# A change to a kernel

A Trainium2 kernel in Tile. Each change is traced through the code before it is run; then its result is given, and at the end why.

## The inputs

From the reference program:

~~~python
D_MODEL = 1024
BATCH = 1
SEQ = 256
DEPTH = 2
GRID_W = 64
CTX_LEN = 256
N_EVEN = (DEPTH + 1) // 2
N_ODD = DEPTH // 2
RMS_EPS = 1e-6
HEAD_DIM = 64
CONV_CH = D_MODEL // 2
CONV_K = 3
ATT_Q_HEADS = (D_MODEL // 2) // HEAD_DIM
ATT_KV_HEADS = ATT_Q_HEADS // 4
ATT_GROUP = ATT_Q_HEADS // ATT_KV_HEADS
ATT_Q_DIM = ATT_Q_HEADS * HEAD_DIM
ATT_KV_DIM = ATT_KV_HEADS * HEAD_DIM
IN_SPLITS = (CONV_CH, 2 * CONV_CH, 3 * CONV_CH, 3 * CONV_CH + ATT_Q_DIM, 3 * CONV_CH + ATT_Q_DIM + ATT_KV_DIM)
IN_PROJ_DIM = 3 * CONV_CH + ATT_Q_DIM + 2 * ATT_KV_DIM
Q_BLOCK = 128
ATT_SCALE = HEAD_DIM ** -0.5
ROPE_THETA = 10000.0
ROPE_AXIS_DIM = HEAD_DIM // 2
RWKV_HEAD = 64
RWKV_HEADS = D_MODEL // RWKV_HEAD
DECAY_LORA = 64
ICLR_LORA = 64
GATE_LORA = 128
GN_EPS = 64e-5
L2_EPS = 1e-12
PEER_HEADS = 8
PEER_NKEYS = 128
PEER_EXPERTS = PEER_NKEYS * PEER_NKEYS
PEER_TOPK = 16
PEER_QDIM = 256
PEER_HALF = PEER_QDIM // 2
PEER_CHUNK = 128
~~~

The reference program's inputs, by name, type and shape:

~~~text
x: float32 [1, 256, 1024]
c: float32 [1, 1024]
ctx: float32 [1, 256, 1024]
c_ctx: float32 [1024]
ada_w: float32 [2, 1024, 6144]
ada_b: float32 [2, 6144]
norm1_g: float32 [2, 1024]
norm2_g: float32 [2, 1024]
ev_w_in: float32 [1, 1024, 2304]
ev_conv_w: float32 [1, 3, 512]
ev_q_gain: float32 [1, 64]
ev_k_gain: float32 [1, 64]
ev_w_out: float32 [1, 1024, 1024]
od_mu: float32 [1, 6, 1024]
od_w_r: float32 [1, 1024, 1024]
od_w_k: float32 [1, 1024, 1024]
od_w_v: float32 [1, 1024, 1024]
od_w_o: float32 [1, 1024, 1024]
od_g1: float32 [1, 1024, 128]
od_g2: float32 [1, 128, 1024]
od_k_k: float32 [1, 1024]
od_k_a: float32 [1, 1024]
od_r_k: float32 [1, 16, 64]
od_w0: float32 [1, 2, 1024]
od_w1: float32 [1, 2, 1024, 64]
od_w2: float32 [1, 2, 64, 1024]
od_a0: float32 [1, 2, 1024]
od_a1: float32 [1, 2, 1024, 64]
od_a2: float32 [1, 2, 64, 1024]
od_gn_w: float32 [1, 1024]
od_gn_b: float32 [1, 1024]
peer_wq: float32 [2, 1024, 2048]
peer_keys: float32 [2, 8, 2, 128, 128]
peer_u: float32 [2, 16384, 1024]
peer_v: float32 [2, 16384, 1024]
~~~

## The kernel

This version passes the check below. Parts that the changes do not touch are left out, as marked.

~~~python
import numpy as np
from contextlib import ExitStack
import concourse.bass as bass
import concourse.tile as tile
from concourse import mybir
F32 = mybir.dt.float32
F32R = mybir.dt.float32r
F16 = mybir.dt.float16
F8 = mybir.dt.float8e4
U32 = mybir.dt.uint32
AF = mybir.ActivationFunctionType
ALU = mybir.AluOpType
AX = mybir.AxisListType
PSUM = bass.MemoryType.PSUM
D = 1024
# ... lines 16 to 18 left out
def make_consts():
# ... lines 20 to 28 left out
    tok = np.arange(256)
    inv = (np.float32(10000.0) ** (-np.arange(0, 32, 2, dtype=np.float32) / np.float32(32))).astype(np.float32)
    row, col = (tok // 64).astype(np.float32), (tok % 64).astype(np.float32)
# ... lines 32 to 50 left out
    where, at = {}, 0
# ... lines 52 to 58 left out
class TopK:
    def __init__(self, k, pool, name):
        self.k, self.pl, self.name = k, pool, name
# ... lines 62 to 64 left out
    def keys(self, hd, b, sc):
        V = self.k.V
        for c in range(2):
            M, X = self.M[:, b, 2 * hd + c], self.X[:, b, 2 * hd + c]
            s2 = self.pl.tile([128, 128], F32, name="s2", bufs=2)
            V.max(M[:, 0:8], sc[:, c])
            V.max_index(X[:, 0:8], M[:, 0:8], sc[:, c])
            V.match_replace(s2, M[:, 0:8], sc[:, c], -3e38)
            V.max(M[:, 8:16], s2)
            V.max_index(X[:, 8:16], M[:, 8:16], s2)
    def pair(self, q):
        k = self.k
        V = k.V
        def tile(shape, dt, name):
            return self.pl.tile([128] + shape, dt, name=name)
# ... lines 80 to 123 left out
            p1 = tile([16, 16, 4], F16, "pr")
# ... lines 125 to 140 left out
        g2 = tile([16, 16, 4], F16, "ge")
# ... lines 142 to 150 left out
    def finish(self, it):
        k = self.k
        for b in range(2):
# ... lines 154 to 158 left out
            k.Y.dma_start(it[:, :, 128 * b:128 * b + 128], iT)
R2 = [slice(0, 64), slice(64, 128)]
def do(gen):
    while True:
        try:
            next(gen)
        except StopIteration as e:
            return e.value
# ... lines 167 to 188 stand in the diff
        self.dsel = k.cst[f"dsel{kn}"]
    def twin(self):
        other = object.__new__(type(self))
        other.__dict__.update(self.__dict__)
        return other
    def at(self, tag):
        return dict(tag=tag) if self.lean else {}
    def load(self, k0):
        k, st, kn, dr, pl, I = self.k, self.st, self.kn, self.dr, self.pl, self.k.I
        Y = k.Y
        self.k0 = k0
        ks, fs = slice(k0, k0 + kn), slice(128 * k0, 128 * (k0 + kn))
        tk = slice(256 * st, 256 * st + 256)
        self.kT = pl.tile([128, kn, 256], F32, name="kT")
        Y.dma_start(self.kT, dr["k"][:, ks, tk])
        if st:
            self.rT = pl.tile([128, kn, 256], F32, name="rT")
            Y.dma_start(self.rT, dr["r"][:, ks, tk])
        self.w2 = pl.tile([128, 128 * kn], F32, name="w2")
        self.a2 = pl.tile([128, 128 * kn], F32, name="a2")
        Y.dma_start(self.w2, I["od_w2"][0].rearrange("d l n -> (d l) n")[:, fs])
        Y.dma_start(self.a2, I["od_a2"][0].rearrange("d l n -> (d l) n")[:, fs])
    def keys(self):
        k, kn, pl, k0 = self.k, self.kn, self.pl, self.k0
        V, S, P, T = k.V, k.S, k.P, k.T
        self.kk = pl.tile([128, kn, 256], F32, name="kk")
        sq = pl.tile([128, 2 * kn, 256], F32, name="sq", tag="lvw") if self.lean else pl.tile([128, kn, 256], F32, name="sq", tag="th")
        for j in range(kn):
            S.activation(self.kk[:, j], self.kT[:, j], AF.Copy, scale=self.cols["k_k"][:, k0 + j:k0 + j + 1])
            S.activation(sq[:, j], self.kk[:, j], AF.Square)
        yield
        p = k.mm()
        for j in range(kn):
            for b in range(2):
                o = 2 * (kn * b + j)
                T.matmul(p[:, o:o + 2], lhsT=sq[:, j, 128 * b:128 * b + 128], rhs=k.cst["half"], start=True, stop=True)
        n = 4 * kn
        rs = pl.tile([128, 2, n], F32, name="rs")
        V.tensor_scalar(rs[:, 0], p[:, 0:n], L2_EPS, None, op0=ALU.add)
        P.tensor_tensor(rs[:, 1], rs[:, 0], k.mhalf[:, :n], ALU.pow)
        rw = pl.tile([128, 2, kn, 2, 64], F32, name="rw", tag="tmp" if self.lean else "cum")
        S.activation(rw.rearrange("p b k h j -> p (b k h) j"), rs[:, 1, :, None].to_broadcast([128, n, 64]), AF.Copy, scale=0.5)
        yield
        yield
        p = k.mm()
        for j in range(kn):
            for b in range(2):
                T.transpose(p[:, 256 * j + 128 * b:256 * j + 128 * b + 128], rw[:, b, j].rearrange("p h j -> p (h j)"), k.ident)
        kkf = self.kk.rearrange("p k n -> p (k n)")
        V.tensor_mul(kkf, kkf, p[:, :256 * kn])
# ... lines 239 to 252 stand in the diff
    def prep_all(self, d):
        k, st, kn, nz, A, pl = self.k, self.st, self.kn, self.nz, self.A, self.pl
# ... lines 255 to 262 stand in the diff
            th, ta = tha[:, 0], tha[:, 1]
        else:
            th = pl.tile([128, kn, 256], F32, name="th")
            ta = pl.tile([128, kn, 256], F32, name="ta")
        for j in range(kn):
            p = k.mm()
            f = slice(128 * j, 128 * j + 128)
            r, dd = (R2[d], 0) if self.lean else (slice(0, 128), d)
            T.matmul(p[:, 0:256], lhsT=self.w2[r, f], rhs=self.lwa[r, dd, 0], start=True, stop=True)
            T.matmul(p[:, 256:512], lhsT=self.a2[r, f], rhs=self.lwa[r, dd, 1], start=True, stop=True)
            ck = slice(k0 + j, k0 + j + 1)
            S.activation(th[:, j], p[:, 0:256], AF.Tanh, bias=cols["w0"][:, d, ck], scale=0.5)
            S.activation(ta[:, j], p[:, 256:512], AF.Tanh, bias=cols["a0"][:, d, ck], scale=0.5)
        thf = th.rearrange("p k n -> p (k n)")
        V.tensor_scalar(thf, thf, 1.0, None, op0=ALU.add)
        if self.lean:
            ck = pl.tile([128, 2, kn, 256], F32, name="ck", tag="lvw")
# ... lines 280 to 291 left out
        px = pl.tile([128, kn, 4, 64], F32, name="pdx", tag="tmp" if self.lean else "th").rearrange("p k c t -> p (k c) t")
# ... lines 293 to 299 left out
        self.px[d] = px
# ... lines 301 to 306 left out
        S.activation(cf, cf, AF.Exp, scale=0.5 * KAPPA)
        bk = pl.tile([128, kn, 4, 2, 64], F32, name="bk")
# ... lines 309 to 314 left out
        V.scalar_tensor_tensor(ta, ta, 1.0, self.kk, op0=ALU.add, op1=ALU.mult)
        V.tensor_mul(b8[:, :, 0], ta.rearrange("p k (c t) -> p (k c) t", t=64), c8)
        self.ks[d], self.bk[d] = kd, bk
    def prep_z(self, d):
        k8 = self.kk.rearrange("p k (c t) -> p (k c) t", t=64)
        px = self.px[d]
        self.z_set(d, 0, lambda z, r: self.k.V.scalar_tensor_tensor(z, k8[r], -2.0, px[r], op0=ALU.mult, op1=ALU.mult))
# ... lines 322 to 327 left out
    def blocks(self, d):
        k, st, kn, nz, A, pl = self.k, self.st, self.kn, self.nz, self.A, self.pl
        V, S, P, T = k.V, k.S, k.P, k.T
        U = self.units
        b8 = self.bk[d].rearrange("p k c m s -> p (k c) m s")
        AM = self.AM[d] = A.tile([128, 2, kn, 4, nz, 64], F32, name=f"AM{d}")
# ... lines 334 to 347 left out
        tok = self.tok[d] = A.tile([128, kn, 4, 128], F32, name=f"tok{d}")
# ... lines 349 to 355 left out
        for hh in range(2):
# ... lines 357 to 359 left out
    def bonus_sum(self):
        k, kn = self.k, self.kn
        ks = self.ks
        k.P.tensor_tensor(ks[0], ks[0], ks[1], ALU.add)
        p = k.mm()
        for j in range(kn):
            ck = slice(self.k0 + j, self.k0 + j + 1)
            k.V.scalar_tensor_tensor(ks[0][:, j], self.rT[:, j], self.cols["r_k"][:, ck], ks[0][:, j], op0=ALU.mult, op1=ALU.mult)
            for c in range(4):
                for r in R2:
                    k.T.matmul(p[r, kn * c + j:kn * c + j + 1], lhsT=ks[0][r, j, 64 * c:64 * c + 64], rhs=k.ones[r, 0:1],
                               start=True, stop=True)
        self.bonus = self.A.tile([128, 4, kn], F32, name="bonus")
        k.V.tensor_copy(self.bonus.rearrange("p c k -> p (c k)"), p[:, 0:4 * kn])
    def solve_begin(self):
        k, U = self.k, self.U
        V = k.V
        X = self.X = U.tile([128, 16, 2, 16], F32, name="X", tag="X0")
        V.transpose(X.rearrange("p t b s -> p (t b s)"), self.Ac.rearrange("p t u -> p (t u)"))
        L = self.L = U.tile([128, 16, 2, 16], F32, name="L", tag="X1")
        V.tensor_scalar(L, X, self.dsel[:, 0:1], None, op0=ALU.mult)
        for b in range(2):
            V.scalar_tensor_tensor(L[:, :, b], X[:, :, b].rearrange("p t s -> p s t"), self.dsel[:, 1:2], L[:, :, b],
                                   op0=ALU.mult, op1=ALU.add)
# ... lines 384 to 390 stand in the diff
    def solve_end(self):
        V, TT = self.k.V, self.TT
        self.X0 = self.U.tile([128, 16, 32], F32, name="X0", tag="X0")
        self.X1 = self.U.tile([128, 16, 32], F32, name="X1", tag="X1")
        V.transpose(self.X0.rearrange("p t (b c) -> p t b c", b=2), TT.rearrange("p b c t -> p t b c"))
        V.transpose(self.X1.rearrange("p t (b c) -> p t b c", b=2), TT.rearrange("p b c t -> p c b t"))
    def levels(self, d):
        k, U = self.k, self.units
# ... lines 399 to 405 stand in the diff
                            k.cst["blk"][:, None, :, None].to_broadcast(sh), ALU.mult)
        az = self.AM[d].rearrange("p h k c a t -> p h (k c) a t")
        def prod(lhs, rhs):
            p = k.mm()
            for u in range(U):
                for r in R2:
# ... lines 412 to 418 stand in the diff
            return x
        x = coupling(0)
# ... lines 421 to 427 stand in the diff
                yield
            yield
            n = 16 << lv
            def half(a, late):
                a = a.rearrange("p u (q e n) -> p u q e n", e=2, n=n)
                return a[:, :, :, 1 if late else 0]
            for dst, lhs, rhs, late in ((r16, w, r16, d == 0), (t16, r16, w, d == 1))[:2 - lv]:
                o = half(dst, late)
                V.tensor_add(o, o, half(prod(lhs, rhs), late))
            yield
    def rows(self, hh):
        return R2[hh]
    def tri(self, d, hh, j, c, a):
        return self.AM[d][:, hh, j, c, a]
    def zop(self, d, hh, j, c, a):
        return self.z[d][R2[hh], j, c, a]
# ... lines 444 to 455 stand in the diff
        heads = [(d, j, hh, R2[hh]) for d in range(2) for j in range(kn) for hh in range(2)]
        def at(p, d, j, r):
            o = 64 * (kn * d + j)
            return p[r, o:o + 64]
        def f4(p):
            return p[:, :N].rearrange("p (d k n) -> p d k n", d=2, k=kn)
        def tile(name):
            return pl.tile([128, 2, kn, 64], F32, name=name, bufs=2 if name == "state" else None)
        rhs = self.ps()
        for d, j, hh, r in heads:
            T.matmul(at(rhs, d, j, r), lhsT=self.tri(d, hh, j, cs[d], 0), rhs=self.UV[d][:, cs[d], j, hh],
                     start=d + j == 0, stop=S0 is None and d + j == kn)
        if S0 is not None:
            for d, j, hh, r in heads:
                T.matmul(at(rhs, d, j, r), lhsT=self.zop(d, hh, j, cs[d], 0), rhs=S0[self.rows(hh), d, j], start=False, stop=d + j == kn)
        rsb = self.right_side(f4(rhs))
        yield
        pu = self.ps()
        for d, j, hh, r in heads:
            T.matmul(at(pu, d, j, r), lhsT=self.rop(d, hh, 4 * j + cs[d]), rhs=rsb(d, hh, j), start=True, stop=True)
        for d in range(2):
            for hh in range(2):
                e = S.copy if hh == 0 else V.tensor_copy
                e(self.UV[d][R2[0], cs[d], :, hh], pu[R2[hh], 64 * kn * d:64 * kn * (d + 1)].rearrange("p (k n) -> p k n", k=kn))
        yield
        Sn = None
        if not last:
            pS = self.ps()
            for d, j, hh, r in heads:
                T.matmul(at(pS, d, j, r), lhsT=self.tok[d][:, j, cs[d], 64 * hh:64 * hh + 64], rhs=self.UV[d][:, cs[d], j, hh],
# ... lines 486 to 488 left out
            if S0 is not None:
                ts = Sn if self.lean else tile("ts")
                V.tensor_add(ts, S0, src)
                src = ts
# ... lines 493 to 499 stand in the diff
            for d, j, hh, r in heads:
                T.matmul(at(py, d, j, r), lhsT=self.tri(d, hh, j, cs[d], 1), rhs=self.UV[d][:, cs[d], j, hh], start=False, stop=d + j == kn)
# ... lines 502 to 505 left out
            else:
                V.tensor_add(yi, yi, f4(py))
# ... lines 508 to 514 stand in the diff
        sh4 = [128, 4, kn, 64]
        vh = pl.tile([128, 4, kn, 64], F32, name="vh", bufs=1)
        for hh in range(2):
            for j in range(kn):
                f = 128 * (self.k0 + j) + 64 * hh
                Y.dma_start(vh[R2[hh], :, j], self.dr["v"][:, 4:8, f:f + 64])
        gw = pl.tile([128, 2, kn, 64], F32, name="gnw", bufs=1)
        for i, nm in enumerate(("od_gn_w", "od_gn_b")):
            src = I[nm]
            for hh in range(2):
                Y.dma_start(gw[R2[hh], i], bass.AP(tensor=src.tensor, offset=src.offset + 128 * self.k0 + 64 * hh,
# ... lines 526 to 545 left out
        for c in range(4):
            for j in range(kn):
                for r in R2:
                    T.matmul(pv[r, j, c], lhsT=yc4[r, c, j], rhs=k.ident[r, r], start=True, stop=True)
        o = pl.tile([128, kn, 256], F32, name="yo", tag="tmp", bufs=1)
# ... lines 551 to 574 stand in the diff
            op(z[R2[hh], :, a, hh], R2[hh])
    def rows(self, hh):
        return slice(0, 128)
    def tri(self, d, hh, j, c, a):
        return self.AM[d][:, j, c, a, hh]
    def zop(self, d, hh, j, c, a):
        return self.z[d][:, j, c, a, hh]
    def rop(self, d, hh, u):
        return self.R[d][:, u, hh]
    def right_side(self, p):
        t = self.padded(2)
        for hh in range(2):
            (self.k.S.copy if hh == 0 else self.k.V.tensor_copy)(t[R2[hh], :, hh], p[R2[hh]].rearrange("p d k n -> p (d k) n"))
        return lambda d, hh, j: t[:, self.kn * d + j, hh]
    def blocks(self, d):
        k, st, kn, nz, A, pl = self.k, self.st, self.kn, self.nz, self.A, self.pl
        V, S, P, T = k.V, k.S, k.P, k.T
        U = self.units
        b8 = self.bk[d].rearrange("p k c m s -> p (k c) m s")
        z = self.z[d].rearrange("p k c a h t -> p (k c) a h t")
        AM = self.AM[d] = A.tile([128, kn, 4, nz, 2, 64], F32, name=f"AM{d}")
        n = 128 * nz
        per = min(512 // n, U)
        af = AM.rearrange("p k c a h t -> p (k c) (a h t)")
        zf = z.rearrange("p u a h t -> p u (a h t)")
        for q in range(U // per):
            p = k.mm()
            pv = p[:, :per * n].rearrange("p (u n) -> p u n", n=n)
# ... lines 603 to 608 stand in the diff
            p = k.mm()
# ... lines 610 to 615 stand in the diff
                            k.cst["blk"][R2[0], None, :, None].to_broadcast([64, U, 4, 16]), ALU.mult)
        V.tensor_reduce(self.Ac[:, :, U * d:U * d + U], tmp.rearrange("p u b t -> p t u b"), axis=AX.X, op=ALU.add)
    def levels(self, d):
        k, U = self.k, self.units
        V, S, P, T = k.V, k.S, k.P, k.T
        r16 = self.R[d] = self.Rz[d]
        t16 = self.padded(1)
        for dst, src, e in ((r16, (self.X0, self.X1)[d], V), (t16, (self.X1, self.X0)[d], P)):
            for hh in range(2):
                sh = [64, U, 4, 16]
                e.tensor_tensor(dst[R2[hh], :, hh].rearrange("p k (b t) -> p k b t", b=4),
                                src[R2[hh], :, U * d:U * d + U].rearrange("p t k -> p k t")[:, :, None, :].to_broadcast(sh),
                                k.cst["blk"][R2[hh], None, :, None].to_broadcast(sh), ALU.mult)
        az = self.AM[d].rearrange("p k c a h t -> p (k c) a h t")
        def prod(lhs, rhs):
            out = []
            for q in range(U // 4):
# ... lines 633 to 636 left out
                out.append(p)
            return out
        def coupling(lv):
            x = self.padded(0)
            for hh in range(2):
                P.tensor_tensor(x[R2[hh], :, hh], az[R2[0], :, 0, hh], k.cst[f"lm{lv + 1}"][R2[0], None, :].to_broadcast([64, U, 64]), ALU.mult)
            return x
        x = coupling(0)
# ... lines 645 to 651 stand in the diff
                x = coupling(1)
# ... lines 653 to 655 left out
            def half(a, late):
                a = a.rearrange("p u (q e n) -> p u q e n", e=2, n=n)
                return a[:, :, :, 1 if late else 0]
            for dst, lhs, rhs, late in ((r16, w, r16, d == 0), (t16, r16, w, d == 1))[:2 - lv]:
                for q, p in enumerate(prod(lhs, rhs)):
                    o = half(dst[:, 4 * q:4 * q + 4].rearrange("p u h n -> p u (h n)"), late)
                    V.tensor_add(o, o, half(p.rearrange("p (u n) -> p u n", u=4), late))
            yield
class K:
    def __init__(self, ctx, tc, I, out, dump=None, stop=None):
        self.ctx, self.tc, self.nc = ctx, tc, tc.nc
        self.I, self.out = I, out
        self._dump = dump or (lambda n, ap: None)
        self.stop = stop
        nc = tc.nc
        self.V, self.S, self.P, self.T, self.Y = nc.vector, nc.scalar, nc.gpsimd, nc.tensor, nc.sync
        self.c = ctx.enter_context(tc.tile_pool(name="consts", bufs=1, reuse_waits="tile"))
        self.dp = ctx.enter_context(tc.tile_pool(name="dram", bufs=1, space=bass.MemoryType.DRAM))
# ... lines 674 to 685 left out
        V, c = self.V, self.c
# ... lines 687 to 692 left out
        return self.ps.tile(list(shape), F32, name=name, tag="mm")
    def acc(self, shape=(128, 512), name="acc"):
        return self.ps.tile(list(shape), F32, name=name, tag="acc")
# ... lines 696 to 700 left out
        self.T.matmul(out, lhsT=ah, rhs=bh, start=start, stop=False)
        self.T.matmul(out, lhsT=al, rhs=bh, start=False, stop=False)
        self.T.matmul(out, lhsT=ah, rhs=bl, start=False, stop=stop)
    def strip(self, pool, w, c0, n=256, perm=False, lean=False, le=None, nh=2):
        nr, nh = (1, 1) if lean else (self.nraw, nh)
        wd = n if lean else 256
        raw = pool.tile([128, 8, wd], F32, name="wraw", bufs=nr)
# ... lines 708 to 717 left out
    def strips(self, pool, specs, ahead=1, **kw):
        q, left = [], list(specs)
# ... lines 720 to 734 left out
    def silu_c(self, pool):
        I = self.I
# ... lines 737 to 745 left out
        self.sc = self.c.tile([128, 8, 4], F32R, name="silu")
# ... lines 747 to 752 left out
    def ada(self, pool, wpool, layer, lean=False, grow=("grow", 1)):
        V, T, S, Y = self.V, self.T, self.S, self.Y
# ... lines 755 to 778 left out
        for ch in range(6):
            perm = ch in (3, 4)
            R = pool.tile([5, D], F32, name="adarow")
# ... lines 782 to 813 left out
        self.Y.dma_start(g, bass.AP(tensor=src.tensor, offset=src.offset, ap=[[0, 128], [1, n]]))
        return g
    def norm_T(self, pool, x, AB, n, st, dst, perm, tag="n_xr"):
# ... lines 817 to 829 left out
        for tp in range(4):
# ... lines 831 to 844 left out
    def layer0(self, hD, xD, iD):
        I, tc, V, S, P, T, Y = self.I, self.tc, self.V, self.S, self.P, self.T, self.Y
        self.nraw = 3
        with ExitStack() as e0, ExitStack() as e1, ExitStack() as e2, ExitStack() as e3:
# ... lines 849 to 1013 left out
            xs = self.norm_split(pn, 0, hs[0], 1, xD[0])
# ... lines 1015 to 1019 left out
            with tc.tile_pool(name="m0s", bufs=3, reuse_waits="tile") as ws:
                self.score(ws, pn, 0, xs, kS, iD[0])
    def pool(self, es, name, bufs, side="left"):
        return es.enter_context(self.tc.tile_pool(name=name, bufs=bufs, reuse_waits="tile", side=side))
# ... lines 1024 to 1037 left out
    def keys_T(self, pl, layer):
        kS = pl.tile([128, 16, 128], F32, name="keysT")
        keys = pl.tile([128, 16, 128], F32, name="keys")
        self.Y.dma_start(keys, self.I["peer_keys"][layer].rearrange("h p k d -> k (h p) d"))
        for q in range(4):
            p = self.mm()
            for i in range(4):
                self.T.transpose(p[:, 128 * i:128 * i + 128], keys[:, 4 * q + i], self.ident)
            self.S.copy(kS[:, 4 * q:4 * q + 4], p.rearrange("p (i n) -> p i n", i=4))
        return kS
    def norm_split(self, pl, layer, h, st, xD):
        xT = pl.tile([128, 8, 256], F32, name="x2T")
        do(self.norm_T(pl, h, self.AB[layer], 1, st, xT, True))
        xs = [pl.tile([128, 8, 256], F32R, name=f"xs{i}") for i in range(2)]
        self.split(xs[0], xs[1], xT)
        self.Y.dma_start(xD, xT)
        self._dump(f"x2T{layer}{st}", xT)
        return xs
    def score(self, wp, pl, layer, xs, kS, iD):
        S, T = self.S, self.T
        tk = TopK(self, pl, f"{layer}")
        ws = self.strips(wp, [(self.I["peer_wq"][layer], 256 * hd) for hd in range(8)], ahead=2, perm=True, nh=3)
        for hd in range(8):
            wh, wl = next(ws)
            p = self.mm()
            for c in range(2):
                for k in range(8):
                    s = slice(128 * c, 128 * c + 128)
                    self.mm3(p[:, 256 * c:256 * c + 256], (wh[:, k, s], wl[:, k, s]), (xs[0][:, k], xs[1][:, k]), k == 0, k == 7)
            qs = wp.tile([128, 2, 256], F32, name="qs")
            S.copy(qs.rearrange("p c n -> p (c n)"), p)
            p = self.acc()
            pv = p.rearrange("p (a c k) -> p a c k", a=2, c=2)
            for a in range(2):
                for c in range(2):
                    T.matmul(pv[:, a, c], lhsT=qs[:, c, 128 * a:128 * a + 128], rhs=kS[:, 2 * hd + c], start=True, stop=True)
            sc = wp.tile([128, 2, 2, 128], F32, name="sc")
            S.copy(sc, pv)
            for a in range(2):
                tk.keys(hd, a, sc[:, a])
            if hd % 2:
                do(tk.pair(hd // 2))
        tk.finish(iD)
    def select_shadow(self, layer, st, hd, xD, iD):
        I, tc, S, T, Y = self.I, self.tc, self.S, self.T, self.Y
        sD = [self.dp.tile([128, 16, 128], F32, name=f"sD{i}") for i in range(2)]
        kD = self.dp.tile([128, 16, 128], F32, name="kD")
        with tc.tile_pool(name="shx", bufs=1, reuse_waits="tile") as px:
            xs = [px.tile([128, 8, 256], F32R, name=f"xs{i}") for i in range(2)]
            with tc.tile_pool(name="shn", bufs=1, reuse_waits="tile") as pn:
# ... lines 1088 to 1098 left out
            with tc.tile_pool(name="shw", bufs=1, reuse_waits="tile") as pw:
                for q in range(4):
                    keys = pw.tile([128, 4, 128], F32, name="keys")
# ... lines 1102 to 1108 left out
                    for hh in range(2):
# ... lines 1110 to 1125 left out
                        sc = pw.tile([128, 2, 2, 128], F32, name="sc")
# ... lines 1127 to 1130 left out
        with tc.tile_pool(name="sht", bufs=1, reuse_waits="tile") as pool:
            tk = TopK(self, pool, f"{layer}s")
            for hd_ in range(8):
                for b in range(2):
                    sc = pool.tile([128, 2, 128], F32, name="scl", bufs=3)
# ... lines 1136 to 1143 left out
    def rwkv_cols(self):
        I, V = self.I, self.V
        cols = self.cols = {}
        with self.tc.tile_pool(name="r2c", bufs=1, reuse_waits="tile") as cp:
            r = cp.tile([104, 128], F32, name="r2row")
            for nm, o, n in (("od_k_k", 0, 8), ("od_k_a", 8, 8), ("od_r_k", 16, 8), ("od_w0", 24, 16), ("od_a0", 40, 16),
                             ("od_mu", 56, 48)):
                src = I[nm]
# ... lines 1152 to 1160 left out
        V.tensor_scalar(ka[:, 0], cc[:, 8:16], 0.5, None, op0=ALU.mult)
        V.tensor_scalar(ka[:, 1], cc[:, 8:16], -0.5, 1.0, op0=ALU.mult, op1=ALU.add)
# ... lines 1163 to 1169 stand in the diff
        ts = slice(t0, t0 + 256)
        nb = 1 if lean else 2
# ... lines 1172 to 1187 stand in the diff
                if st == 0:
                    if k < 4:
# ... lines 1190 to 1194 left out
                elif k < 4:
# ... lines 1196 to 1202 left out
                elif k < 6:
# ... lines 1204 to 1209 left out
            if not lean:
                xx = px.tile([128, 8, 256], F32, name="xx")
                for k in range(8):
                    shift(k)
            def mix(m, out):
# ... lines 1215 to 1222 stand in the diff
                        yield
            ng = 1024 // n
            left = []
# ... lines 1226 to 1232 stand in the diff
                        o += w.shape[1]
                    raws.append((raw, o))
            def strip(le=V):
                raw, m = raws.pop(0)
                wh = wp.tile([128, 8, n], F32R, name="wh", bufs=nb)
                wl = wp.tile([128, 8, n], F32R, name="wl", bufs=nb)
                self.split(wh[:, :, :m], wl[:, :, :m], raw[:, :, :m], le)
                load()
# ... lines 1241 to 1251 stand in the diff
                yield
                x = []
                yield from mix(m, x)
# ... lines 1255 to 1261 left out
                Y.dma_start(dr[name][:, ts], o)
                yield
            def feat(m, name):
                x = []
                yield from mix(m, x)
                for g in range(ng):
                    wh, wl = strip(P if g % 2 else V)
                    yield
                    for c in range(n // 128):
                        p = self.mm()
                        s = slice(128 * c, 128 * c + 128)
                        for k in range(8):
                            self.mm3(p[:, :256], (wh[:, k, s], wl[:, k, s]), x[k], k == 0, k == 7)
                        o = pl.tile([128, 256], F32, name="pout")
                        S.copy(o, p[:, :256])
                        Y.dma_start(dr[name][:, n // 128 * g + c, ts], o)
                    yield
# ... lines 1279 to 1284 stand in the diff
                wh, wl = strip(P if g % 2 else V)
                yield
                if lean:
# ... lines 1288 to 1293 left out
                for tb in range(2):
                    p = self.mm()
                    s = slice(128 * tb, 128 * tb + 128)
                    if lean:
# ... lines 1298 to 1301 left out
                    o = pl.tile([128, 256], F32, name="xm" if lean else "pout")
                    S.copy(o[:, :n], p[:, :n])
                    for cp in range(2):
# ... lines 1305 to 1311 stand in the diff
        yield from self.rwkv_project(0, hd, dr, lean)
        with tc.tile_pool(name="sU", bufs=1, reuse_waits="tile") as U, tc.tile_pool(name="sA", bufs=1, reuse_waits="tile") as A, tc.tile_pool(name="sP", bufs=1, reuse_waits="tile") as tp:
            sc = Scan(self, 0, 1, dr, A, tp, U, lean=True)
            def front(g):
                sc.load(g)
                yield
                yield from sc.keys()
                yield
                sc.prep_all(0)
            yield from front(0)
            for g in range(8):
                yield
                sc.start()
                sc.prep_z(0)
                yield
                sc.blocks(0)
# ... lines 1328 to 1339 left out
                sc.solve_end()
                for d in range(2):
                    yield from sc.levels(d)
                cur = sc.twin()
                nxt = front(g + 1) if g < 7 else iter(())
                Sd = None
                for i in range(4):
                    it = cur.step(i, Sd)
                    while True:
                        try:
                            next(it)
                        except StopIteration as e:
                            Sd = e.value
                            break
                        next(nxt, None)
                        yield
# ... lines 1356 to 1425 stand in the diff
                V.tensor_mul(y[:, k], y[:, k], p[:, :256])
            yh = pl.tile([128, 8, 256], F32R, name="yh")
# ... lines 1428 to 1439 stand in the diff
        NT = 128 * NP
        with ExitStack() as es:
            pl = es.enter_context(tc.tile_pool(name="pp", bufs=2, reuse_waits="tile"))
# ... lines 1443 to 1445 left out
            def begin(n):
                layer, st, xd, itd, hd, last = passes[n]
                it = pl.tile([128, 3, 256], F32, name="it", tag="oh")
                Y.dma_start(it, itd)
                i16 = pl.tile([128, 2, 256], F16, name="i16", bufs=1)
                V.tensor_copy(i16, it[:, 0:2])
                V.tensor_scalar(it[:, 2], it[:, 2], 32768.0, None, op0=ALU.mult)
                g16 = pl.tile([128, 2, 256], F16, name="g16", bufs=1)
                V.tensor_copy(g16[:, 0], it[:, 2])
                V.tensor_sub(g16[:, 1], it[:, 2], g16[:, 0])
# ... lines 1456 to 1465 left out
            def gen(gq, j):
# ... lines 1467 to 1474 left out
                A = [pl.tile([128, 32, 16], F16, name=f"A{i}", bufs=1) for i in range(2)]
# ... lines 1476 to 1547 left out
            def finish(n):
                layer, st, xd, itd, hd, last = passes[n]
# ... lines 1550 to 1606 left out
    def run(self):
        tc, I = self.tc, self.I
        dp = self.dp
        hD = [dp.tile([128, 2, D], F32, name=f"hD{i}") for i in range(2)]
        xD = [dp.tile([128, 8, 256], F32, name=f"xD{i}") for i in range(2)]
        iD = [dp.tile([128, 3, 256], F32, name=f"iD{i}") for i in range(2)]
# ... lines 1613 to 1616 left out
        dr, sS, yD = self.mixer1_tensors()
        def ada1():
            with tc.tile_pool(name="a1w", bufs=1, reuse_waits="tile") as wp, tc.tile_pool(name="ada1", bufs=1, reuse_waits="tile") as ap:
# ... lines 1620 to 1648 left out
def kernel(**inputs):
# ... lines 1650 to 1652 left out
    arrays, I = {}, {}
    for name in _INS + ['consts']:
        a = CONSTS if name == 'consts' else np.ascontiguousarray(inputs[name])
        arrays[f"in_{name}_dram"] = a
        I[name] = nc.dram_tensor(f"in_{name}_dram", a.shape, mybir.dt.from_np(a.dtype), kind="ExternalInput").ap()
# ... lines 1658 to 1663 left out
~~~

## The check

Each version is built for the chip and then run in the instruction-level simulator with its race detector on. The run must end, and the outputs must be finite and agree with the reference within bounds. A version can fail by a data race, a semaphore race, a deadlock, NaN or inf, wrong values, a read of memory that it has not written, or a refusal by the build. The simulator fills memory that was never written with NaN and refuses most reads of bytes that still belong to an earlier tile. Tile gives a tile its slot at its first write; tiles of one tag take their slots in the order in which the code first writes them, while other ready work may be reordered; a deadlock over slots is found when the kernel is built.

## Change 1, to the kernel above

~~~diff
--- before.py
+++ after.py
@@ -167,22 +167,19 @@
 class Scan:
     def __init__(self, k, st, kn, dr, A, pl, U, lean=False):
         self.k, self.st, self.kn, self.cols, self.dr = k, st, kn, k.cols, dr
-        self.A, self.pl, self.U, self.lean = A, pl, U, lean
+        self.A, self.pl, self.ql, self.U, self.lean = A, pl, pl, U, lean
         self.ps = k.mm if lean else k.acc
         self.nz = 1 + st
         self.units = 4 * kn
         V = k.V
         ss = slice(256 * st, 256 * st + 256)
-        self.lwa = U.tile([128, 1 if lean else 2, 2, 256], F32, name="lwa")
+        self.lwa = pl.tile([128, 1 if lean else 2, 2, 256], F32, name="lwa", bufs=1) if not lean else U.tile([128, 1, 2, 256], F32, name="lwa")
         for d in range(2):
             if not lean:
                 V.memset(self.lwa[R2[1 - d], d], 0.0)
             for i, nm in enumerate(("lw", "la")):
                 k.Y.dma_start(self.lwa[R2[d], 0 if lean else d, i], dr[nm][R2[d], ss])
         self.alloc()
-        if not lean:
-            self.Ac = U.tile([128, 16, 32], F32, name="Ac")
-            V.memset(self.Ac, 0.0)
         self.TT = U.tile([128, 2, 16, 16], F32, name="TT")
         V.memset(self.TT, 0.0)
         V.memset(self.TT.rearrange("p g c t -> p g (c t)")[:, :, ::17], 1.0)
@@ -239,14 +236,10 @@
     def start(self):
         k, st, kn, k0, dr, A = self.k, self.st, self.kn, self.k0, self.dr, self.A
         fs = slice(128 * k0, 128 * (k0 + kn))
-        self.UV = [A.tile([128, 4, kn, 2, 64], F32, name=f"UV{d}") for d in range(2)]
+        self.UV = [(A if self.lean else self.ql).tile([128, 4, kn, 2, 64], F32, name=f"UV{d}", bufs=1) for d in range(2)]
         for d in range(2):
             k.P.memset(self.UV[d][R2[0]], 0.0)
             k.Y.dma_start(self.UV[d][R2[1]].rearrange("p c k h i -> p c (k h i)"), dr["v"][:, 4 * st:4 * st + 4, fs])
-        if self.lean:
-            self.Ac = self.U.tile([128, 16, 32], F32, name="Ac", tag="X1")
-            self.k.V.memset(self.Ac, 0.0)
-        self.AM, self.tok, self.R = [None] * 2, [None] * 2, [None] * 2
     def prep(self, d):
         self.prep_all(d)
         self.prep_z(d)
@@ -255,8 +248,11 @@
         V, S, P, T = k.V, k.S, k.P, k.T
         k0, cols, U = self.k0, self.cols, self.units
         if d == 0:
-            self.PC = A.tile([128, 4, 2, kn], F32, name="PC", bufs=2)
+            self.PC = A.tile([128, 4, 2, kn], F32, name="PC", bufs=2 if self.lean else 1)
             self.operands()
+            self.AM, self.tok, self.R = [None] * 2, [None] * 2, [None] * 2
+            self.Ac = self.U.tile([128, 16, 32], F32, name="Ac", tag="X1")
+            V.memset(self.Ac, 0.0)
             self.ks, self.bk, self.px = [None] * 2, [None] * 2, [None] * 2
         if self.lean:
             tha = pl.tile([128, 2, kn, 256], F32, name="tha", tag="th")
@@ -384,7 +380,7 @@
     def solve_rows(self, t0, t1):
         V, TT, L = self.k.V, self.TT, self.L
         for t in range(t0, t1):
-            pr = (self.pl if self.lean else self.U).tile([128, 2, 15 * 15], F32, name="prod", tag="bk" if self.lean else "prod")
+            pr = self.pl.tile([128, 2, 15 * 15], F32, name="prod", tag="bk" if self.lean else "prod")
             pv = pr[:, :, :t * t].rearrange("p g (c s) -> p g c s", c=t)
             V.tensor_tensor(pv, TT[:, :, 0:t, 0:t], L[:, t, :, None, 0:t].to_broadcast([128, 2, t, t]), ALU.mult)
             V.tensor_reduce(TT[:, :, 0:t, t], pv, axis=AX.X, op=ALU.add)
@@ -399,7 +395,7 @@
         V, S, P, T = k.V, k.S, k.P, k.T
         sh = [128, U, 4, 16]
         r16 = self.R[d] = self.A.tile([128, U, 64], F32, name=f"R{d}")
-        t16 = self.pl.tile([128, U, 64], F32, name="t16", **self.at("th"))
+        t16 = self.ql.tile([128, U, 64], F32, name="t16", **self.at("th"))
         for dst, src, e in ((r16, (self.X0, self.X1)[d], V), (t16, (self.X1, self.X0)[d], V if self.lean else P)):
             e.tensor_tensor(dst.rearrange("p k (b t) -> p k b t", b=4),
                             src[:, :, U * d:U * d + U].rearrange("p t k -> p k t")[:, :, None, :].to_broadcast(sh),
@@ -412,7 +408,7 @@
                     T.matmul(p[r, 64 * u:64 * u + 64], lhsT=lhs[r, u], rhs=rhs[r, u], start=True, stop=True)
             return p[:, :64 * U].rearrange("p (u n) -> p u n", n=64)
         def coupling(lv):
-            x = self.pl.tile([128, U, 64], F32, name="xz", **self.at("bk"))
+            x = self.ql.tile([128, U, 64], F32, name="xz", **self.at("bk"))
             for hh in range(2):
                 e = V if self.lean and hh else P
                 e.tensor_tensor(x[R2[hh]], az[R2[0], hh, :, 0], k.cst[f"lm{lv + 1}"][R2[0], None, :].to_broadcast([64, U, 64]), ALU.mult)
@@ -421,7 +417,7 @@
         for _ in range(4 - d):
             yield
         for lv in range(2):
-            w = self.pl.tile([128, U, 64], F32, name="lvw", bufs=1, tag="lvw")
+            w = self.ql.tile([128, U, 64], F32, name="lvw", bufs=1, tag="lvw")
             S.copy(w, prod(x, t16))
             if lv == 0:
                 x = coupling(1)
@@ -444,12 +440,12 @@
     def rop(self, d, hh, u):
         return self.R[d][R2[hh], u]
     def right_side(self, p):
-        t = self.pl.tile([128, 2, self.kn, 64], F32, name="rsb")
+        t = self.ql.tile([128, 2, self.kn, 64], F32, name="rsb")
         self.k.S.copy(t[:, 0], p[:, 0])
         self.k.V.tensor_copy(t[:, 1], p[:, 1])
         return lambda d, hh, j: t[R2[hh], d, j]
     def step(self, i, S0, last=False):
-        k, st, kn, pl = self.k, self.st, self.kn, self.pl
+        k, st, kn, pl = self.k, self.st, self.kn, self.ql
         V, S, T = k.V, k.S, k.T
         cs = (i, 3 - i)
         N = 128 * kn
@@ -493,7 +489,7 @@
             V.tensor_tensor(Sn, src, self.PC[:, i, :, :, None].to_broadcast([128, 2, kn, 64]), ALU.mult)
         if st:
             if i == 0:
-                self.y = self.A.tile([128, 4, kn, 64], F32, name="y", bufs=1)
+                self.y = pl.tile([128, 4, kn, 64], F32, name="y", bufs=1)
             py = self.ps()
             for d, j, hh, r in heads:
                 T.matmul(at(py, d, j, r), lhsT=self.zop(d, hh, j, cs[d], 1), rhs=S0[self.rows(hh), d, j], start=d + j == 0, stop=False)
@@ -508,7 +504,7 @@
         yield
         return Sn
     def readout(self, yD):
-        k, kn, pl, U, I = self.k, self.kn, self.pl, self.units, self.k.I
+        k, kn, pl, U, I = self.k, self.kn, self.ql, self.units, self.k.I
         V, S, P, T, Y = k.V, k.S, k.P, k.T, k.Y
         y8 = self.y.rearrange("p c k n -> p (c k) n")
         sh = [128, U, 64]
@@ -551,24 +547,28 @@
         S.copy(o, p[:, :256 * kn].rearrange("p (k n) -> p k n", k=kn))
         Y.dma_start(yD[:, self.k0:self.k0 + kn], o)
 class ScanPad(Scan):
+    def zeros(self, t):
+        for hh in range(2):
+            self.k.P.memset(t[R2[hh], :, 1 - hh], 0.0)
+        return t
+    def parity(self, pool):
+        self.As.append((pool, [pool.tile([128, self.kn, 4, self.nz, 2, 64], F32, name=f"zr{d}") for d in range(2)]))
+        for t in self.As[-1][1]:
+            self.zeros(t.rearrange("p k c a h t -> p (k c a) h t"))
     def alloc(self):
-        U, kn = self.U, self.kn
+        self.As = []
+    def late(self, pool):
         pad = [128, self.units, 2, 64]
-        self.zr = [[U.tile([128, kn, 4, self.nz, 2, 64], F32, name=f"zr{b}{d}") for d in range(2)] for b in range(2)]
-        self.Rz = [U.tile(pad, F32, name=f"Rz{d}") for d in range(2)]
-        self.xz = [U.tile(pad, F32, name=f"xz{b}") for b in range(2)]
-        self.wz = [U.tile(pad, F32, name="wz")]
-        self.rz = [U.tile([128, 2 * kn, 2, 64], F32, name=f"rz{b}") for b in range(2)]
-        self.turn = [0, 0, 0]
-        for t in [t.rearrange("p k c a h t -> p (k c a) h t") for row in self.zr for t in row] + self.xz + self.wz + self.Rz + self.rz:
-            for hh in range(2):
-                self.k.P.memset(t[R2[hh], :, 1 - hh], 0.0)
+        return dict(ql=pool, Rz=[self.zeros(pool.tile(pad, F32, name=f"Rz{d}", bufs=1)) for d in range(2)],
+                    sets=[[self.zeros(pool.tile([128, n, 2, 64], F32, name=f"{nm}{i}", bufs=1)) for i in range(nb)]
+                          for nm, n, nb in (("xz", self.units, 1), ("wz", self.units, 1), ("rz", 2 * self.kn, 2))],
+                    turn=[0, 0, 0])
     def padded(self, i):
-        ts = (self.xz, self.wz, self.rz)[i]
+        ts = self.sets[i]
         self.turn[i] += 1
         return ts[self.turn[i] % len(ts)]
     def operands(self):
-        self.z = self.zr[(self.k0 // self.kn) % 2]
+        pass
     def z_set(self, d, a, op):
         z = self.z[d].rearrange("p k c a h t -> p (k c) a h t")
         for hh in range(2):
@@ -603,6 +603,7 @@
             for u in range(per):
                 T.matmul(pv[:, u], lhsT=b8[:, q * per + u].rearrange("p m s -> p (m s)"), rhs=zf[:, q * per + u], start=True, stop=True)
             V.tensor_tensor(af[:, q * per:q * per + per], pv, k.cst[f"mask{d}"][:, None, :n].to_broadcast([128, per, n]), ALU.mult)
+            yield
         tok = self.tok[d] = A.tile([128, kn, 4, 128], F32, name=f"tok{d}")
         tf = tok.rearrange("p k c j -> p (k c j)")
         for q in range(U // 4):
@@ -610,6 +611,7 @@
             for u in range(4):
                 T.transpose(p[:, 128 * u:128 * u + 128], b8[:, 4 * q + u].rearrange("p m s -> p (m s)"), k.ident)
             (S.copy if q == 0 else V.tensor_copy)(tf[:, 512 * q:512 * q + 512], p)
+            yield
         tmp = pl.tile([128, U, 4, 16], F32, name="tmp", bufs=1)
         for hh in range(2):
             P.tensor_tensor(tmp[R2[hh]], AM.rearrange("p k c a h (b t) -> p (k c) a h b t", b=4)[R2[0], :, 0, hh],
@@ -645,7 +647,7 @@
         for _ in range(4 - d):
             yield
         for lv in range(2):
-            w = self.pl.tile([128, U, 2, 64], F32, name="lvw", bufs=1, tag="lvw")
+            w = self.ql.tile([128, U, 2, 64], F32, name="lvw", bufs=1, tag="lvw")
             for q, p in enumerate(prod(x, t16)):
                 S.copy(w[:, 4 * q:4 * q + 4].rearrange("p u h n -> p (u h n)"), p)
             if lv == 0:
@@ -1163,7 +1165,7 @@
         cols["ka"] = ka
         self.ones = self.c.tile([128, 1], F32, name="ones")
         V.memset(self.ones, 1.0)
-    def rwkv_project(self, st, hd, dr, lean=False):
+    def rwkv_project(self, st, hd, dr, lean=False, side="left"):
         I, tc, V, S, P, T, Y = self.I, self.tc, self.V, self.S, self.P, self.T, self.Y
         mu, AB = self.cols["mu"], self.AB[1]
         t0 = 256 * st
@@ -1172,16 +1174,16 @@
         n = 128 if lean else 256
         self.nraw = 3
         with ExitStack() as es:
-            px = es.enter_context(tc.tile_pool(name="r1x", bufs=1, reuse_waits="tile"))
+            px = self.pool(es, "r1x", 1, side)
             xT = px.tile([128, 8, 256], F32, name="xT1")
-            with tc.tile_pool(name="r1n", bufs=1, reuse_waits="tile") as np_:
+            with tc.tile_pool(name="r1n", bufs=1, reuse_waits="tile", side=side) as np_:
                 h = np_.tile([128, 2, D], F32, name="h1")
                 Y.dma_start(h, hd)
                 yield from self.norm_T(np_, h, AB, 0, 1 - st, xT, False)
             yield
             self._dump(f"xT1{st}", xT)
-            wp = es.enter_context(tc.tile_pool(name="r1w", bufs=2, reuse_waits="tile"))
-            pl = es.enter_context(tc.tile_pool(name="r1", bufs=nb))
+            wp = self.pool(es, "r1w", 2, side)
+            pl = self.pool(es, "r1", nb, side)
             def shift(k):
                 x, e = xT[:, k], (P if k % 2 else V)
                 o = pl.tile([128, 256], F32, name="xx") if lean else xx[:, k]
@@ -1215,8 +1217,8 @@
                 for k in range(8):
                     x = pl.tile([128, 256], F32, name="xm")
                     V.scalar_tensor_tensor(x, shift(k) if lean else xx[:, k], mu[:, m, k:k + 1], xT[:, k], op0=ALU.mult, op1=ALU.add)
-                    h = pl.tile([128, 256], F32R, name="xmh", bufs=8 * nb)
-                    l = pl.tile([128, 256], F32R, name="xml", bufs=8 * nb)
+                    h = pl.tile([128, 256], F32R, name="xmh", bufs=8 if lean else 12)
+                    l = pl.tile([128, 256], F32R, name="xml", bufs=8 if lean else 12)
                     self.split(h, l, x, P if k % 2 else V)
                     out.append((h, l))
                     if k % 2:
@@ -1226,7 +1228,7 @@
             def load():
                 if left:
                     src = left.pop(0)
-                    raw = wp.tile([128, 8, n], F32, name="wraw", bufs=1 if lean else 4)
+                    raw = wp.tile([128, 8, n], F32, name="wraw", bufs=1 if lean else 2)
                     o = 0
                     for w in src:
                         Y.dma_start(raw[:, :, o:o + w.shape[1]], w.rearrange("(k p) n -> p k n", p=128))
@@ -1241,11 +1243,11 @@
                 return wh, wl
             raws = []
             left += [[I["od_w1"][0, 0], I["od_w1"][0, 1]], [I["od_a1"][0, 0], I["od_a1"][0, 1]]]
-            for w in ("od_w_k", "od_w_v") + (("od_w_r",) if st else ()):
+            for w in ("od_w_k", "od_w_r", "od_w_v") if st else ("od_w_k", "od_w_v"):
                 left += [[I[w][0][:, n * g:n * g + n]] for g in range(ng)]
             if st:
                 left.append([I["od_g1"][0]])
-            for _ in range(1 if lean else 3):
+            for _ in range(1 if lean else 2):
                 load()
             def lora(m, func, name):
                 wh, wl = strip()
@@ -1279,6 +1281,9 @@
             yield from lora(1, AF.Tanh, "lw")
             yield from lora(4, AF.Copy, "la")
             yield from feat(2, "k")
+            if st:
+                yield "k"
+                yield from feat(0, "r")
             x = []
             yield from mix(3, x)
             for g in range(ng):
@@ -1305,7 +1310,6 @@
                         Y.dma_start(dr["v"][:, 4 * st + 2 * tb + cp, n * g:n * g + n], o[R2[cp], :n])
                 yield
             if st:
-                yield from feat(0, "r")
                 yield from lora(5, AF.Sigmoid, "lg")
     def rwkv_ctx(self, hd, dr, sS, lean=True):
         tc = self.tc
@@ -1356,70 +1360,88 @@
                 for _ in nxt:
                     yield
                 self.Y.dma_start(sS[:, :, g:g + 1], Sd)
-    def rwkv_latent(self, dr, sS, yD):
-        tc = self.tc
-        kn = 2
-        with tc.tile_pool(name="sU", bufs=1, reuse_waits="tile") as U, tc.tile_pool(name="sA", bufs=2, reuse_waits="tile") as A, tc.tile_pool(name="sP", bufs=2, reuse_waits="tile") as tp:
-            sc = [ScanPad(self, 1, kn, dr, A, tp, U)]
-            sc.append(sc[0].twin())
-            ng = 8 // kn
-            sc[0].load(0)
-            do(sc[0].keys())
-            for g in range(-1, ng):
-                a, b = sc[g % 2] if g >= 0 else None, sc[(g + 1) % 2] if g + 1 < ng else None
-                if a:
-                    Sd = tp.tile([128, 2, kn, 64], F32, name="Sin")
-                    self.Y.dma_start(Sd, sS[:, :, kn * g:kn * g + kn])
-                if b:
-                    b.start()
-                for d in range(2):
-                    if b:
-                        b.prep(d)
-                    if a:
-                        do(a.levels(d))
-                for i in range(4):
-                    if a:
-                        Sd = do(a.step(i, Sd, i == 3))
-                    if b and i < 2:
-                        b.blocks(i)
-                        if i == 1:
-                            b.bonus_sum()
-                            b.solve_begin()
-                            b.solve_rows(1, 4)
-                    elif b:
-                        b.solve_rows((4, 11)[i - 2], (11, 16)[i - 2])
-                    if i == 1 and g + 2 < ng:
-                        nxt = sc[g % 2].twin()
-                        nxt.load(kn * (g + 2))
-                        do(nxt.keys())
-                if b:
-                    b.solve_end()
-                if a:
-                    self._dump(f"y{g}", a.y)
-                    a.readout(yD)
-                if g + 2 < ng:
-                    sc[g % 2] = nxt
     def mixer1_tensors(self):
         dp = self.dp
         dr = {n: dp.tile(s, F32, name="d_" + n) for n, s in
               dict(lw=[128, 512], la=[128, 512], lg=[128, 512], k=[128, 8, 512], r=[128, 8, 512], v=[64, 8, 1024]).items()}
         return dr, dp.tile([128, 2, 8, 64], F32, name="d_S"), dp.tile([128, 8, 256], F32, name="d_y")
-    def mixer1(self, hd, dr, sS, yD, xD=None, iD=None):
-        I, tc, V, T = self.I, self.tc, self.V, self.T
-        do(self.rwkv_project(1, hd, dr))
-        self.rwkv_latent(dr, sS, yD)
+    def mixer1(self, hd, dr, sS, yD, xD, iD):
+        I, tc, V, S, T, Y = self.I, self.tc, self.V, self.S, self.T, self.Y
+        kn, ng = 2, 4
+        with ExitStack() as e0, ExitStack() as e1, ExitStack() as e2, ExitStack() as e3:
+            U = self.pool(e0, "sU", 1)
+            A0 = self.pool(e1, "sA0", 1, "right")
+            tp = self.pool(e2, "sP", 2, "right")
+            pj = self.rwkv_project(1, hd, dr, side="right")
+            while next(pj) != "k":
+                pass
+            sc = ScanPad(self, 1, kn, dr, None, tp, U)
+            sc.parity(A0)
+            def prepare(g):
+                c = sc.twin()
+                c.A, c.z = c.As[g % 2]
+                c.load(kn * g)
+                yield c
+                yield from c.keys()
+                for d in range(2):
+                    c.prep_all(d)
+                    yield
+                    c.prep_z(d)
+                    yield
+                for d in range(2):
+                    yield from c.blocks(d)
+                c.bonus_sum()
+                c.solve_begin()
+                yield
+                for t in range(1, 16):
+                    c.solve_rows(t, t + 1)
+                    yield
+                c.solve_end()
+            def solve(g, c):
+                Sd = c.ql.tile([128, 2, kn, 64], F32, name="Sin")
+                Y.dma_start(Sd, sS[:, :, kn * g:kn * g + kn])
+                c.start()
+                for d in range(2):
+                    yield from c.levels(d)
+                for i in range(4):
+                    Sd = yield from c.step(i, Sd, i == 3)
+                self._dump(f"y{g}", c.y)
+                c.readout(yD)
+            def merge(main, side):
+                alive = [main, side]
+                while alive:
+                    for it in list(alive):
+                        if next(it, alive) is alive:
+                            alive.remove(it)
+            pre = prepare(0)
+            cur = next(pre)
+            merge(pj, pre)
+            late = self.pool(e3, "sL", 1)
+            sc.parity(late)
+            more = sc.late(late)
+            for g in range(ng):
+                cur.__dict__.update(more)
+                pre = prepare(g + 1) if g + 1 < ng else iter(())
+                nxt = next(pre, None)
+                if nxt is None:
+                    e2.close()
+                    e1.close()
+                merge(solve(g, cur), pre)
+                cur = nxt
+            e3.close()
+            e0.close()
         with ExitStack() as es:
             pl = self.pool(es, "r3", 1)
             ew = es.enter_context(ExitStack())
             wp = self.pool(ew, "r3w", 2)
             h = pl.tile([128, 2, D], F32, name="h3")
-            self.Y.dma_start(h, hd)
+            Y.dma_start(h, hd)
             y = pl.tile([128, 8, 256], F32, name="y3")
-            self.Y.dma_start(y, yD)
+            Y.dma_start(y, yD)
             lg = pl.tile([128, 256], F32, name="lg3")
-            self.Y.dma_start(lg, dr["lg"][:, 256:])
+            Y.dma_start(lg, dr["lg"][:, 256:])
             g2 = pl.tile([128, D], F32, name="g2")
-            self.Y.dma_start(g2, I["od_g2"][0])
+            Y.dma_start(g2, I["od_g2"][0])
             for k in range(8):
                 p = self.mm()
                 T.matmul(p[:, :256], lhsT=g2[:, 128 * k:128 * k + 128], rhs=lg, start=True, stop=True)
@@ -1428,12 +1450,11 @@
             yl = pl.tile([128, 8, 256], F32R, name="yl")
             self.split(yh, yl, y)
             self.out_proj(wp, pl, I["od_w_o"][0], yh, yl, (1, 0), h)
-            self.Y.dma_start(hd, h)
-            if xD is not None:
-                kS = self.keys_T(pl, 1)
-                xs = self.norm_split(pl, 1, h, 0, xD)
-                ew.close()
-                self.score(self.pool(ew, "r3s", 3), pl, 1, xs, kS, iD)
+            Y.dma_start(hd, h)
+            kS = self.keys_T(pl, 1)
+            xs = self.norm_split(pl, 1, h, 0, xD)
+            ew.close()
+            self.score(self.pool(ew, "r3s", 3), pl, 1, xs, kS, iD)
     def peer_passes(self, passes, shadow=None):
         I, tc, V, S, P, T, Y = self.I, self.tc, self.V, self.S, self.P, self.T, self.Y
         NP = len(passes)
~~~

### Trace

1. The diff, hunk by hunk.
 - `Scan.__init__`: adds `ql`, moves the latent `lwa` to `pl`, and drops the up-front `Ac`.
 - `start`: UV comes from `ql` for the latent scan; `Ac` and the AM/tok/R lists leave.
 - `prep_all(0)`: PC gets one buffer in the latent scan; the lists and `Ac` (pool U, tag X1) arrive.
 - `solve_rows`: prod goes to `pl`, tag "prod" or "bk".
 - `levels`, `right_side`, `step`, `readout`: scratch moves to `ql`.
 - `ScanPad`: `parity` and `late` replace `alloc`; xz has 1 buffer, wz 1, rz 2.
 - `ScanPad.blocks`: becomes a generator.
 - `rwkv_project`: pools take a side, xmh/xml get 12 buffers, wraw gets 2; weights go in the order k, r, v; `yield "k"` stands between feature k and feature r.
 - `rwkv_latent`: removed.
 - `mixer1`: merges projection with `prepare(0)`, then `solve(g)` with `prepare(g + 1)`. DRAM tiles d_k, d_r, d_v, d_lw, d_la are touched.

2. `ql` and the twins. `cur.__dict__.update(more)` gives the solving twin `ql`, `Rz`, `sets` and `turn`. It runs before `merge(solve(g, cur), pre)`, and `padded` is only reached from `levels` and `right_side`, both inside `solve`. `solve` also reads `c.ql` for Sin after the update. `prepare` uses `pl` and `A`. The names exist when they are read.

3. `Ac` moved. In the context scan, `front` calls `sc.prep_all(0)` before `sc.start()`. If `start` still reset AM, tok and R, that would be harmless there, but it no longer does so. `cur = sc.twin()` keeps references to its own lists, and `prep_all(0)` of the next group binds new lists on `sc`. No list is shared across groups.

4. Does `Ac` on tag X1 block the latent merge? `Ac` of group g+1 is first written in `prep_all(0)`, while `levels(1)` of group g still has to read `self.X1`. The memset waits for the release of X1. By hand: `keys` yields 3 times, then come `prep_all(0)`, `prep_z(0)`, `prep_all(1)` and `prep_z(1)`, then `blocks(0)`. There U = 8, n = 256 and per = 2, so it yields 4 times for AM and twice for tok before anything needs `Ac`. `levels(1)` needs X0, X1, the AM of its own group and PSUM slots. PSUM tiles of `blocks(0)` are freed by writes to AM and tok, which do not need `Ac`. The printed lines show no cycle.

5. Pool nesting. sA0 and sP are opened on the right before the first `next(pj)`, so r1x, r1w and r1 lie inside them. `merge(pj, pre)` runs `pj` to its end, which closes these pools before sL opens on the left. For g = 3, `next(iter(()), None)` gives None, and e2 and e1 close before `solve(3, cur)`. Group 3 has `c.As[1]`, which is the late pool, and its scratch is `ql`, also late. X0 and X1 are in U. Nothing in sP or sA0 is needed by the printed solve lines. `sc.parity(late)` also precedes `prepare(1)`, which indexes `As[1]`.

6. Single xz. `turn % 1` is 0, so `coupling(1)` overwrites the tile that `prod(x, t16)` has just read. The write follows the read in the code, and Tile orders the WAR pair. Each write covers the same diagonal halves, and the zeros from `zeros` stay. This closes.

7. Weight order. `left` gets the two loras, then k, r, v, then g1. The consumers run lora 1, lora 4, k, r, v, lora 5. The order of `strip` calls matches, with n = 256 and ng = 4 for each.

8. Which DRAM bytes exist at the marker? `while next(pj) != "k": pass` runs lora 1 ("lw"), lora 4 ("la") and `feat(2, "k")`. `feat` writes `dr[name][:, n // 128 * g + c, ts]` for g = 0..3 and c = 0, 1, so chunks 0 to 7 of d_k, columns 256:512, are written. `lwa`, loaded in the constructor after this, reads d_lw and d_la, both written. These are in order.

9. What does the first `next(pre)` read? `prepare(0)` runs `c = sc.twin()`, then `c.load(kn * g)` with g = 0, and only then `yield c`. With st = 1, `load` issues `Y.dma_start(self.kT, dr["k"][:, ks, tk])`, which is covered by step 8, and then `Y.dma_start(self.rT, dr["r"][:, ks, tk])` with ks = 0:2 and tk = 256:512.

10. Who has written d_r[:, 0:2, 256:512] by then? The generator `pj` is suspended at `yield "k"`, and the next statement, `yield from feat(0, "r")`, has not been entered. Its writes are traced only inside `merge(pj, pre)`, after `cur = next(pre)` has returned. The context pass has st = 0, and there the r feature is under `if st:`, both before and after the change, so it writes no d_r. Other printed lines only create it as `r=[128, 8, 512]`.

11. Could Tile still put the load behind the projection? Dependencies follow the order in which instructions are traced. The load of rT comes first, so the later `Y.dma_start(dr[name][...], o)` is at most a write after read and waits for the load. No reordering turns it into a producer. In the old code `do(self.rwkv_project(1, hd, dr))` finished before any `load`, so r was complete.

12. The later trips are sound: `prepare(1)` starts after `merge(pj, pre)`, so chunks 2:4 exist, and 4:6 and 6:8 likewise. UV and vh read d_v only in `solve`, after the projection. Only group 0 reads early, and it does so on every schedule. Its rT would feed `bonus_sum` through `self.rT[:, j]` and so the output, but the read itself comes first.

13. Weighing. The certain fault is the read of d_r for group 0 before any write of it. It is met at the rT load, ahead of any NaN reaching the output. Wrong finite values are not expected, since the memory is fresh and not stale. The left-out lines of `run` could only alter this by filling d_r, and nothing printed does that. The forecast is a read of never-written memory, reported as such by the build or by the simulator; the lesser alternative is that its NaN fill shows first.

Verdict before the run: it reads memory that it has not written, or goes out of bounds (chance of passing: 4 in 100).

### Result

The version produced NaN or inf.

~~~text
NonfiniteError: d_r_3882 has 65536 nan elements, 100%
~~~

## Trying a fix

Steps 9 and 10 found this. The 65536 NaN elements of `d_r_3882` are 128 × 2 × 256, all of what group 0's `rT` load takes. A repair can trace `feat(0, "r")` before that load; moving the marker supplies this for every later use of `rT` too.

~~~diff
--- before.py
+++ after.py
@@ -1283,6 +1283,6 @@
             yield from feat(2, "k")
             if st:
+                yield from feat(0, "r")
                 yield "k"
-                yield from feat(0, "r")
             x = []
             yield from mix(3, x)
~~~

All eight chunks of d_k and d_r, columns 256:512, are traced before `load`, so both loads wait for their producers. Value and gate projections still merge with `prepare(0)`, and the weight order k, r, v, g1 stays. No tile or buffer is added, so the space total holds. The interleaving of PSUM and scratch tiles changes, which brings a small risk of a slot deadlock; a fault later in `solve`, hidden until now, is the larger risk. Chance of passing: 83 in 100.

The patched version passed the check.

The run confirms that tracing `feat(0, "r")` before `load` clears the NaN; the feared slot deadlock and later fault in `solve` did not show, and no chip ran it. The patch cures the fault. It gives up the interleaving of the r projection with `prepare(0)`, more than needed: group 0 reads chunks 0 and 1, which strip g = 0 writes. Value and gate projections still merge.

## Why change 1 failed

The rule comes from Tile's dependency tracking over the traced code: a load needs its producer traced before it. A write traced later is only a write after that read and cannot become its source. Before the change, `do(self.rwkv_project(1, hd, dr))` ran to its end ahead of every latent `load`, which protected these lines.

The output could be wrong on a chip too (not run): rT could take whatever DRAM held, and `bonus_sum` multiplies by it.

The trace in hindsight. Steps 9 and 10 decided it. The NaN report, ranked in step 13 as the lesser alternative, is how the check named the unwritten read.

Step 4 is false where it says the `blocks` yields come "before anything needs `Ac`": `V.memset(self.Ac, 0.0)` stands in `prep_all(0)`, ahead of `blocks(0)`. Its doubt about a slot cycle on X1 is settled by the patched version, which keeps those lines and builds. The nesting in step 5 and the single xz in step 6 are likewise in the patched version. Step 13 leaned on left-out lines of `run` not filling d_r; the message bears that out.

To carry over. When a producer generator is paused at a marker so that a consumer can start early, list what the consumer's setup and each of its steps read, and check that each write is traced before the read that needs it. For what is read before the producer is resumed, that means before the marker.
